# Gates phase: new slots for the key squares, the inverse roots and the unit keys, and finer output saves for the last token tile

A Trainium2 kernel in raw Bass, reviewed for correctness before it was run.

## The reference

~~~python
import math
import jax, jax.numpy as jnp
from jax import lax
import numpy as np
D_MODEL = 1024
BATCH = 1
SEQ = 2048
DEPTH = 1
HEAD_DIM = 64
MIX_WIDTH = D_MODEL
RWKV_WIDTH = MIX_WIDTH // 2
ATTN_WIDTH = MIX_WIDTH - RWKV_WIDTH
RWKV_HEADS = RWKV_WIDTH // HEAD_DIM
ATTN_Q_HEADS = ATTN_WIDTH // HEAD_DIM
ATTN_KV_HEADS = 2
ATTN_GROUP = ATTN_Q_HEADS // ATTN_KV_HEADS
DECAY_LORA = 64
ICLR_LORA = 64
GATE_LORA = 128
N_DIRS = 2
WINDOW = 128
BLOCK = 128
REL_BUCKETS = 32
REL_MAX_DIST = 128
D_FF = ((8 * D_MODEL // 3 + 127) // 128) * 128
CONV_WIDTH = 3
NORM_EPS = 1e-6
LNX_EPS = 64e-5
RWKV_SPLITS = [RWKV_WIDTH, 2 * RWKV_WIDTH, 3 * RWKV_WIDTH,
               3 * RWKV_WIDTH + DECAY_LORA, 3 * RWKV_WIDTH + DECAY_LORA + ICLR_LORA]
RWKV_COLS = 3 * RWKV_WIDTH + DECAY_LORA + ICLR_LORA + GATE_LORA
KV_COLS = ATTN_KV_HEADS * HEAD_DIM
ATTN_COLS = ATTN_WIDTH + 2 * KV_COLS
N_IN = RWKV_COLS + ATTN_COLS
kernel_name = "hybrid_rwkv7_swa_convglu_encoder"
def rms_norm(x, g, eps=NORM_EPS):
    xf = x.astype(jnp.float32)
    y = xf * lax.rsqrt(jnp.mean(xf * xf, axis=-1, keepdims=True) + eps)
    return (y * g.astype(jnp.float32)).astype(x.dtype)
def t5_bucket(rel):
    nb = REL_BUCKETS // 2
    max_exact = nb // 2
    ret = jnp.where(rel > 0, nb, 0)
    n = jnp.abs(rel)
    large = max_exact + (jnp.log(jnp.maximum(n, 1).astype(jnp.float32) / max_exact)
                         / math.log(REL_MAX_DIST / max_exact) * (nb - max_exact)).astype(jnp.int32)
    large = jnp.minimum(large, nb - 1)
    return ret + jnp.where(n < max_exact, n, large)
def rwkv7_step(S, inp):
    r, w, k, v, a, b = inp
    sa = jnp.einsum('dbhvk,dbhk->dbhv', S, a)
    S = S * w[..., None, :] + sa[..., None] * b[..., None, :] + v[..., :, None] * k[..., None, :]
    y = jnp.einsum('dbhvk,dbhk->dbhv', S, r)
    return S, y
def rwkv7_bidir(p, mu_prev, mu_next, w0, w2, a0, a2, g2, k_k, k_a, r_k, lnx_w, lnx_b):
    B, T, _ = p.shape
    H, N, C = RWKV_HEADS, HEAD_DIM, RWKV_WIDTH
    pf = p.astype(jnp.float32)
    prev = jnp.pad(pf, ((0, 0), (1, 0), (0, 0)))[:, :-1]
    nxt = jnp.pad(pf, ((0, 0), (0, 1), (0, 0)))[:, 1:]
    pf = pf + mu_prev * (prev - pf) + mu_next * (nxt - pf)
    r, k, v, xw, xa, xg = jnp.split(pf, RWKV_SPLITS, axis=-1)
    w_raw = w0[:, None, None, :] + jnp.einsum('btr,drc->dbtc', jnp.tanh(xw), w2)
    decay = jnp.exp(-jnp.exp(-jax.nn.softplus(-w_raw) - 0.5))
    iclr = jax.nn.sigmoid(a0[:, None, None, :] + jnp.einsum('btr,drc->dbtc', xa, a2))
    gate = jax.nn.sigmoid(xg) @ g2
    heads = lambda t: t.reshape(t.shape[:-1] + (H, N))
    kk = heads(k * k_k)
    kk = kk * lax.rsqrt(jnp.sum(kk * kk, axis=-1, keepdims=True) + 1e-12)
    kd = k[None] * (1.0 + (iclr - 1.0) * k_a)
    b = heads(iclr) * kk[None]
    def dirs(t):
        t = jnp.stack([t[0], jnp.flip(t[1], axis=1)])
        return jnp.moveaxis(t, 2, 0)
    shared = lambda t: jnp.broadcast_to(t[None], (N_DIRS,) + t.shape)
    xs = (dirs(shared(heads(r))), dirs(heads(decay)), dirs(heads(kd)),
          dirs(shared(heads(v))), dirs(shared(-kk)), dirs(b))
    S0 = jnp.zeros((N_DIRS, B, H, N, N), jnp.float32)
    _, y = lax.scan(rwkv7_step, S0, xs)
    y = jnp.moveaxis(y, 0, 2)
    y = y[0] + jnp.flip(y[1], axis=1)
    mu = jnp.mean(y, axis=-1, keepdims=True)
    var = jnp.mean(jnp.square(y - mu), axis=-1, keepdims=True)
    y = ((y - mu) * lax.rsqrt(var + LNX_EPS)).reshape(B, T, C) * lnx_w + lnx_b
    bonus = jnp.sum(heads(r) * heads(kd[0] + kd[1]) * r_k, axis=-1, keepdims=True) * heads(v)
    return ((y + bonus.reshape(B, T, C)) * gate).astype(p.dtype)
def banded_attention(q, k, v, q_gain, k_gain, rel_bias, sink):
    B, T, _ = q.shape
    nb = T // BLOCK
    q = rms_norm(q.reshape(B, T, ATTN_Q_HEADS, HEAD_DIM), q_gain)
    k = rms_norm(k.reshape(B, T, ATTN_KV_HEADS, HEAD_DIM), k_gain)
    v = v.reshape(B, T, ATTN_KV_HEADS, HEAD_DIM)
    qb = q.reshape(B, nb, BLOCK, ATTN_KV_HEADS, ATTN_GROUP, HEAD_DIM)
    def windows(t):
        tp = jnp.pad(t, ((0, 0), (BLOCK, BLOCK), (0, 0), (0, 0)))
        tp = tp.reshape(B, nb + 2, BLOCK, ATTN_KV_HEADS, HEAD_DIM)
        return jnp.concatenate([tp[:, :-2], tp[:, 1:-1], tp[:, 2:]], axis=2)
    kw, vw = windows(k), windows(v)
    s = jnp.einsum('bnqhgd,bnkhd->bnhgqk', qb, kw).astype(jnp.float32) * (HEAD_DIM ** -0.5)
    q_off = jnp.arange(BLOCK)[:, None]
    k_off = jnp.arange(3 * BLOCK)[None, :] - BLOCK
    rel = k_off - q_off
    bias = rel_bias[t5_bucket(rel)].astype(jnp.float32)
    bias = jnp.transpose(bias, (2, 0, 1)).reshape(ATTN_KV_HEADS, ATTN_GROUP, BLOCK, 3 * BLOCK)
    k_pos = jnp.arange(nb)[:, None] * BLOCK + k_off
    valid = (jnp.abs(rel) <= WINDOW)[None] & ((k_pos >= 0) & (k_pos < T))[:, None, :]
    s = jnp.where(valid[None, :, None, None], s + bias, -jnp.inf)
    sink_l = sink.astype(jnp.float32).reshape(ATTN_KV_HEADS, ATTN_GROUP)[None, None, :, :, None, None]
    m = jnp.maximum(jnp.max(s, axis=-1, keepdims=True), sink_l)
    pr = jnp.exp(s - m)
    denom = jnp.sum(pr, axis=-1, keepdims=True) + jnp.exp(sink_l - m)
    o = jnp.einsum('bnhgqk,bnkhd->bnqhgd', (pr / denom).astype(v.dtype), vw)
    return o.reshape(B, T, ATTN_WIDTH)
def conv_glu(h, w_up, conv_w, conv_b, w_down):
    T = h.shape[1]
    u = h @ w_up
    pad = CONV_WIDTH // 2
    up = jnp.pad(u, ((0, 0), (pad, pad), (0, 0)))
    u = sum(up[:, i:i + T] * conv_w[i] for i in range(CONV_WIDTH)) + conv_b
    g, val = jnp.split(u, 2, axis=-1)
    return (jax.nn.silu(g) * val) @ w_down
def setup_inputs(seed: int = 0) -> dict:
    key = jax.random.key(seed)
    ks = jax.random.split(key, 26)
    L, C = DEPTH, RWKV_WIDTH
    nrm = lambda k, shape, s: jax.random.normal(k, shape, jnp.float32) * s
    return {
        "x": nrm(ks[0], (BATCH, SEQ, D_MODEL), 1.0),
        "g_mix": 1.0 + nrm(ks[1], (L, D_MODEL), 0.02),
        "w_in": nrm(ks[2], (L, D_MODEL, N_IN), D_MODEL ** -0.5),
        "mu_prev": jax.random.uniform(ks[3], (L, RWKV_COLS), jnp.float32, 0.0, 0.5),
        "mu_next": jax.random.uniform(ks[4], (L, RWKV_COLS), jnp.float32, 0.0, 0.5),
        "w0": jax.random.uniform(ks[5], (L, N_DIRS, C), jnp.float32, -6.5, -1.0),
        "w2": nrm(ks[6], (L, N_DIRS, DECAY_LORA, C), 0.1),
        "a0": nrm(ks[7], (L, N_DIRS, C), 0.3),
        "a2": nrm(ks[8], (L, N_DIRS, ICLR_LORA, C), 0.5 * ICLR_LORA ** -0.5),
        "g2": nrm(ks[9], (L, GATE_LORA, C), GATE_LORA ** -0.5),
        "k_k": 0.85 + nrm(ks[10], (L, C), 0.05),
        "k_a": 1.0 + nrm(ks[11], (L, C), 0.05),
        "r_k": nrm(ks[12], (L, RWKV_HEADS, HEAD_DIM), 0.1),
        "lnx_w": 1.0 + nrm(ks[13], (L, C), 0.02),
        "lnx_b": nrm(ks[14], (L, C), 0.01),
        "q_gain": 1.0 + nrm(ks[15], (L, HEAD_DIM), 0.02),
        "k_gain": 1.0 + nrm(ks[16], (L, HEAD_DIM), 0.02),
        "rel_bias": nrm(ks[17], (REL_BUCKETS, ATTN_Q_HEADS), 0.3),
        "sink": nrm(ks[18], (L, ATTN_Q_HEADS), 0.5),
        "w_out": nrm(ks[19], (L, MIX_WIDTH, D_MODEL), MIX_WIDTH ** -0.5),
        "g_ffn": 1.0 + nrm(ks[20], (L, D_MODEL), 0.02),
        "w_up": nrm(ks[21], (L, D_MODEL, 2 * D_FF), D_MODEL ** -0.5),
        "conv_w": nrm(ks[22], (L, CONV_WIDTH, 2 * D_FF), CONV_WIDTH ** -0.5),
        "conv_b": nrm(ks[23], (L, 2 * D_FF), 0.01),
        "w_down": nrm(ks[24], (L, D_FF, D_MODEL), D_FF ** -0.5),
    }
def reference(x, g_mix, w_in, mu_prev, mu_next, w0, w2, a0, a2, g2, k_k, k_a, r_k, lnx_w, lnx_b,
              q_gain, k_gain, rel_bias, sink, w_out, g_ffn, w_up, conv_w, conv_b, w_down):
    for l in range(DEPTH):
        h = rms_norm(x, g_mix[l])
        proj = h @ w_in[l]
        p_rwkv = proj[..., :RWKV_COLS]
        q = proj[..., RWKV_COLS:RWKV_COLS + ATTN_WIDTH]
        k = proj[..., RWKV_COLS + ATTN_WIDTH:RWKV_COLS + ATTN_WIDTH + KV_COLS]
        v = proj[..., RWKV_COLS + ATTN_WIDTH + KV_COLS:]
        y_rwkv = rwkv7_bidir(p_rwkv, mu_prev[l], mu_next[l], w0[l], w2[l], a0[l], a2[l], g2[l],
                             k_k[l], k_a[l], r_k[l], lnx_w[l], lnx_b[l])
        y_attn = banded_attention(q, k, v, q_gain[l], k_gain[l], rel_bias, sink[l])
        x = x + jnp.concatenate([y_rwkv, y_attn], axis=-1) @ w_out[l]
        x = x + conv_glu(rms_norm(x, g_ffn[l]), w_up[l], conv_w[l], conv_b[l], w_down[l])
    return x
_drawn_inputs = setup_inputs
def setup_inputs(seed=0):
    import zlib
    import numpy as np
    out = dict(_drawn_inputs(seed))
    spreads = {}
    factors = {'g_mix': 3.504,
     'w2': 4.276,
     'lnx_w': 28.062,
     'lnx_b': 60.821,
     'q_gain': 8.0,
     'k_gain': 8.0,
     'rel_bias': 7.87,
     'sink': 8.0,
     'g_ffn': 12.647,
     'conv_b': 24.917}
    for name, (base, spread) in spreads.items():
        noise = np.random.default_rng([zlib.crc32(name.encode()), seed]).standard_normal(out[name].shape)
        drawn = base * np.exp(spread * noise) if base else spread * noise
        out[name] = __import__('jax').numpy.asarray(drawn.astype(out[name].dtype))
    for name, factor in factors.items():
        out[name] = (out[name] * factor).astype(out[name].dtype)
    return out
~~~

## The kernel before

This version passed the check below.

Parts that the change does not touch are left out, as marked.

~~~python
from contextlib import ExitStack
import numpy as np
import concourse.bass as bass
from concourse import mybir
ALU = mybir.AluOpType
ACT = mybir.ActivationFunctionType
AX_X = mybir.AxisListType.X
F32 = mybir.dt.float32
F32R = mybir.dt.float32r
P = 128
T = 2048
DM = 1024
KD = DM // P
NT = 512
TN = T // NT
HD = 64
RW = 512
RU = RW // P
R_TILES = 14
AH = 8
L = 64
NCH = T // L
NB = T // P
FT = 22
EPS = 1e-6
LNX_EPS = 64e-5
KAPPA = float(np.exp(-0.5))
NEG = -1e30
CONST_COLS = dict(ident=128, heads_ones=128, all_ones=128)
MASK_COLS = dict(halves=2, both0=128, both1=128, running0=128, running1=128)
# ... lines 31 to 58 left out
def semaphores(nc, ctx, phase, names):
    return {n: ctx.enter_context(nc.semaphore(f"{phase}_{n}")) for n in names}
# ... lines 61 to 67 left out
STEP = 16
BIAS_COPIES = STEP + P // STEP - 1
def first_block(nc, K):
    QK = AH // 2 + 1
    MT = QK + 1
    ITEMS = TN * MT
    SCALE = {3: range(0, 2), 4: range(2, 5), 5: range(5, 8)}
    HIGH = {4: range(0, 4), 5: range(4, 8)}
    with ExitStack() as ctx:
        sb = lambda n, s, t=F32: ctx.enter_context(nc.sbuf_tensor("first_" + n, s, t))
        ps = lambda n, s: ctx.enter_context(nc.psum_tensor("first_" + n, s, F32))
        S = semaphores(nc, ctx, "first", [
# ... lines 80 to 109 left out
        def slots(eng, body):
            for g in range(ITEMS):
                body(g, g // MT, g % MT)
        with nc.Block() as block:
            @block.sync
            def _(sp):
# ... lines 116 to 133 left out
                def body(g, n, m):
                    if g + 2 < ITEMS:
                        load_w(g + 2)
                    if m == 0 and n + 1 < TN:
# ... lines 138 to 147 left out
            def _(pe):
# ... lines 149 to 190 left out
                slots(pe, body)
                turn_v(ITEMS - 1)
            @block.scalar
            def _(act):
# ... lines 195 to 245 left out
                def body(g, n, m):
                    if g + 1 < ITEMS:
                        split(g + 1)
                    if g >= 1:
# ... lines 250 to 258 left out
                slots(act, body)
                copy_v(ITEMS - 1)
            @block.gpsimd
            def _(pool):
# ... lines 263 to 273 left out
                def body(g, n, m):
                    if g + 1 < ITEMS:
                        split(g + 1)
                    if n + 1 < TN and m >= 3:
# ... lines 278 to 322 left out
def attention_block(nc, K):
    HH = AH // 2
    W = 3 * P
    ITEMS = NB * AH
    PB = 2 * HH
    GROUPS = ITEMS // HH
    SCALE, TURN, WEIGH = 5, 7, 9
    with ExitStack() as ctx:
        sb = lambda n, s: ctx.enter_context(nc.sbuf_tensor("attention_" + n, s, F32))
        ps = lambda n, s: ctx.enter_context(nc.psum_tensor("attention_" + n, s, F32))
        S = semaphores(nc, ctx, "attention", [
# ... lines 334 to 347 left out
        ident = K.const("ident")
        items = [(i, i // AH, i % AH) for i in range(ITEMS)]
        def window(b):
            return (P if b == 0 else 0, 2 * P if b == NB - 1 else W)
# ... lines 352 to 362 left out
        def slots(eng, *stages):
            last = max(lag for lag, _ in stages)
            for i in range(ITEMS + last):
                for lag, stage in stages:
                    if 0 <= i - lag < ITEMS:
                        stage(*items[i - lag])
        with nc.Block() as block:
            @block.sync
            def _(sp):
                rows = K.bias_rows
                def load(b):
                    done(sp, "scored", (b - 1) * AH)
                    for j in range(2):
# ... lines 376 to 378 left out
                sp.wait_ge(S["q_zeroed"], 1)
                load(0)
                load(1)
                for a in range(P // STEP):
                    src = bass.AP(rows.tensor, P - 1 + a * (512 - STEP),
                                  [[511, STEP], [BIAS_COPIES * 512, AH], [1, W]])
                    sp.dma_start(bias[a * STEP:(a + 1) * STEP], src).then_inc(S["bias_in"], 16)
                for b in range(NB):
                    if b + 2 < NB:
                        load(b + 2)
                    for j in range(2):
                        sp.wait_ge(S["out_copied"], 2 * b + j + 1)
# ... lines 391 to 503 left out
def rwkv_project_block(nc, K):
    RKV = 3 * RU
    with ExitStack() as ctx:
        sb = lambda n, s, t=F32: ctx.enter_context(nc.sbuf_tensor("rwkv_project_" + n, s, t))
        S = semaphores(nc, ctx, "rwkv_project", ["padded", "keep_a", "keep_set", "w_in", "w_hi", "w_lo"]
# ... lines 509 to 517 left out
        p_proj = ctx.enter_context(nc.psum_tensor("p_rwkv", [P, 2, TN, NT], F32))
# ... lines 519 to 521 left out
        with nc.Block() as block:
            @block.sync
            def _(sp):
                def load(m):
                    sp.dma_start(w[:, :, :].rearrange("p k c -> p (k c)"),
                                 w_dram[:, bass.ds(m, 1), :]).then_inc(S["w_in"], 16)
                load(0)
                sp.wait_ge(S["w_lo"], 1)
                load(1)
                sp.wait_ge(S["lora_in"], 16)
                for d in range(2):
# ... lines 533 to 537 left out
                with sp.Fori(1, RKV // 2 + 1) as i:
                    for b in range(2):
                        sp.wait_ge(S["w_lo"], i * 2 + b)
                        load(i * 2 + b)
                        sp.wait_ge(S[f"mixed2{b}"], i)
                        sp.dma_start(store[:, bass.ds(i * 2 - 2 + b, 1)].rearrange("p m c t -> p (m c) t"),
# ... lines 544 to 550 left out
                    tile(0, b, True, False)
                with eng.Fori(1, R_TILES // 2 - 1) as i:
                    for b in range(2):
                        tile(i, b, False, False)
                for b in range(2):
                    tile(R_TILES // 2 - 1, b, False, True)
            @block.tensor
            def _(pe):
                def tile(g, b, first, last):
                    pe.wait_ge(S["w_lo"], g * 2 + b + 1)
                    for n in range(TN):
                        if not first:
                            pe.wait_ge(S[f"copied{b}"], (g - 1) * TN + n + 1)
                        toks = slice(n * NT, (n + 1) * NT)
                        for k in range(KD):
                            mm = product(pe, p_proj[:, b, n], w_hi[:, b, k], w_lo[:, b, k],
                                         K.h_hi[:, k, toks], K.h_lo[:, k, toks], k == 0, k == KD - 1)
                        mm.then_inc(S[f"projected{b}"], 1)
                pairs(pe, tile)
            @block.scalar
            def _(act):
                def split(m, b):
                    act.wait_ge(S["w_in"], m * 16 + 16)
                    nc.scalar.copy(w_hi[:, b], w[:, :, :]).then_inc(S["w_hi"], 1)
                split(0, 0)
                act.wait_ge(S["padded"], 2)
                act.dma_start(K.lora[:, :, :], K.d["lora"]).then_inc(S["lora_in"], 16)
                def tile(g, b, first, last):
                    if b == 0:
                        if not first:
                            act.wait_ge(S["projected1"], g * TN)
                        split(g * 2 + 1, 1)
                    elif not last:
                        act.wait_ge(S["projected0"], g * TN + TN)
                        split(g * 2 + 2, 0)
                    for n in range(TN):
                        act.wait_ge(S[f"projected{b}"], g * TN + n + 1)
                        if n == 0 and not first:
                            act.wait_ge(S[f"mixed2{b}"], g)
                        nc.scalar.copy(raw[:, b, 1 + n * NT:1 + (n + 1) * NT],
                                       p_proj[:, b, n]).then_inc(S[f"copied{b}"], 1)
                        if last and b == 1 and n == 1:
                            act.wait_ge(S["mixed20"], R_TILES // 2)
                            nc.scalar.activation(K.xw[0:64, :], mix[0:64, 0], ACT.Tanh).then_inc(S["lora_copied"], 1)
                            nc.scalar.copy(K.xw[64:128, :], mix[64:128, 0]).then_inc(S["lora_copied"], 1)
                pairs(act, tile)
            @block.vector
            def _(dve):
                def split(m, b):
                    dve.wait_ge(S["w_hi"], m + 1)
                    nc.vector.tensor_tensor(w_lo[:, b], w[:, :, :], w_hi[:, b].bitcast(F32),
                                            ALU.subtract).then_inc(S["w_lo"], 1)
                split(0, 0)
                for b in range(2):
                    nc.vector.memset(raw[:, b, 0:T + 2:T + 1], 0.0).then_inc(S["padded"], 1)
                nc.vector.tensor_scalar(keep[:, :], mu_p, -1.0, 1.0, ALU.mult, ALU.add).then_inc(S["keep_a"], 1)
                dve.wait_ge(S["keep_a"], 1)
                nc.vector.tensor_tensor(keep[:, :], keep[:, :], mu_n, ALU.subtract).then_inc(S["keep_set"], 1)
                dve.wait_ge(S["keep_set"], 1)
                def tile(g, b, first, last):
                    m = bass.ds(g * 2 + b, 1)
                    if not (last and b):
                        split(g * 2 + b + 1, 1 - b)
                    if last and b:
                        mixed(g, b, m, K.xg, slice(0, T - NT - 1), TN - 1, 1)
                        mixed(g, b, m, K.xg, slice(T - NT - 1, T), TN, 2)
                    else:
                        mixed(g, b, m, mix[:, b], slice(0, T), TN, 1, not first)
                def mixed(g, b, m, to, at, quarters, nth, reused=False):
                    here, left, right = (slice(at.start + j, at.stop + j) for j in (1, 0, 2))
                    dve.wait_ge(S[f"copied{b}"], g * TN + quarters)
                    if reused:
                        dve.wait_ge(S[f"stored{b}"], g * 16)
                    nc.vector.tensor_scalar(to[:, at], raw[:, b, here], keep[:, m], None,
                                            ALU.mult).then_inc(S[f"mixed0{b}"], 1)
                    dve.wait_ge(S[f"mixed0{b}"], g + nth)
                    nc.vector.scalar_tensor_tensor(out=to[:, at], in0=raw[:, b, left], scalar=mu_p[:, m],
                                                   in1=to[:, at], op0=ALU.mult, op1=ALU.add).then_inc(
                        S[f"mixed1{b}"], 1)
                    dve.wait_ge(S[f"mixed1{b}"], g + nth)
                    nc.vector.scalar_tensor_tensor(out=to[:, at], in0=raw[:, b, right], scalar=mu_n[:, m],
                                                   in1=to[:, at], op0=ALU.mult, op1=ALU.add).then_inc(
                        S[f"mixed2{b}"], 1)
                pairs(dve, tile)
        end_phase(nc, S)
GATES = ("csum0", "b1_0", "kd_0", "kk", "csum1", "b1_1", "kd_1")
GATE = {n: slice(RU * j, RU * j + RU) for j, n in enumerate(GATES)}
def gates_block(nc, K):
    CN = NT // L
    TT = NT // P
    ITEMS = 2 * RU
    RAW_AT = {0: 1, ITEMS + 3: 2, 2 * ITEMS + 3: 3}
    ROOTS_AT = {4: 0, ITEMS + 2: 1, 2 * ITEMS - 1: 2, 3 * ITEMS - 1: 3}
    SUMS_AT = {5: 0, ITEMS + 2: 1, 2 * ITEMS - 1: 2, 3 * ITEMS - 1: 3}
    UNIT_AT = {6: 0, ITEMS + 2: 1, 2 * ITEMS - 1: 2, 3 * ITEMS - 1: 3}
    IRING = 9
    with ExitStack() as ctx:
        sb = lambda n, s: ctx.enter_context(nc.sbuf_tensor("gates_" + n, s, F32))
        ps = lambda n, s: ctx.enter_context(nc.psum_tensor("gates_" + n, s, F32))
        S = semaphores(nc, ctx, "gates", [
            "tok_lora", "iclr_lora", "ss", "csum", "sig", "iclr", "sq", "log", "inv", "row", "kk", "b1",
            "ones", "less", "csum_out", "keep", "kd", "kn", "w_in", "k_in0", "k_in1", "saved0", "saved1"])
        lora = K.lora
        tri = sb("tri", [P, 2, P])
        row = sb("row", [P, T])
        keys = sb("keys", [P, 2, CN, RU, L])
        out = sb("out", [P, 2, CN, len(GATES) * RU, L])
        kk = sb("kk", [P, RU, NT])
        inv = sb("inv", [P, RU, NT])
        iclr = sb("iclr", [P, IRING, NT])
        keep = sb("keep", [P, 2, NT])
        sig = sb("sig", [P, 2, RW])
        less = sb("less", [P, RU])
        p_tok = ps("p_tok", [P, 2, RW])
        p_iclr = ps("p_iclr", [P, 2, NT])
        p_csum = ps("p_csum", [P, 2, RU, P])
        p_ss = ps("p_ss", [P, 2, NT])
        by_chunk = lambda ap: ap.rearrange("p (c t) -> p c t", t=L)
        group = lambda name: GATE[name].start
        items = [(n, i, i // RU, i % RU) for n in range(TN) for i in range(ITEMS)]
        def done(eng, name, n):
            if n > 0:
                eng.wait_ge(S[name], n)
        def out_free(eng, n):
            if n >= 2:
                eng.wait_ge(S[f"saved{n % 2}"], 16 * len(GATES) if n % 2 == 0 else 32)
        with nc.Block() as block:
            @block.sync
            def _(sp):
                src = K.rkv.rearrange("c p m t -> p c (m t)")
                dst = K.gates.rearrange("c p m t -> p c (m t)")
                def load(n):
                    sp.dma_start(keys[:, n % 2].rearrange("p c m t -> p c (m t)"),
                                 src[:, n * CN:(n + 1) * CN, RU * L:2 * RU * L]).then_inc(
                        S[f"k_in{n % 2}"], 16)
                load(0)
                load(1)
                for n in range(TN):
                    def save(first, last):
                        at = slice(group(first) * L, (group(last) + RU) * L)
                        sp.dma_start(dst[:, n * CN:(n + 1) * CN, at],
                                     out[:, n % 2, :, group(first):group(last) + RU].rearrange(
                                         "p c m t -> p c (m t)")).then_inc(S[f"saved{n % 2}"], 16)
                    if n == 0:
                        done(sp, "csum_out", RU)
                        save("csum0", "csum0")
                        done(sp, "kd", RU)
                        save("kd_0", "kd_0")
                        done(sp, "kn", 1)
                        save("kk", "kk")
                        done(sp, "csum_out", ITEMS)
                        save("csum1", "csum1")
                        done(sp, "kd", ITEMS)
                        save("kd_1", "kd_1")
                        done(sp, "kk", 1)
                        load(2)
                        done(sp, "b1", RU)
                        save("b1_0", "b1_0")
                        done(sp, "b1", ITEMS)
                        save("b1_1", "b1_1")
                        continue
                    done(sp, "csum_out", n * ITEMS + RU)
                    done(sp, "b1", n * ITEMS + RU)
                    done(sp, "kd", n * ITEMS + RU)
                    done(sp, "kn", n + 1)
                    save("csum0", "kk")
                    done(sp, "csum_out", (n + 1) * ITEMS)
                    done(sp, "b1", (n + 1) * ITEMS)
                    done(sp, "kd", (n + 1) * ITEMS)
                    if n + 2 < TN:
                        done(sp, "kk", n + 1)
                        load(n + 2)
                    save("csum1", "kd_1")
                sp.wait_ge(S["saved0"], 16 * (len(GATES) + 2))
                sp.wait_ge(S["saved1"], 64)
            @block.tensor
            def _(pe):
                def sums(n):
                    done(pe, "sq", n + 1)
                    for u in range(RU):
                        done(pe, "log", (n * RU + u) // 2)
                        pe.matmul(p_ss[:, u % 2], K.const("heads_ones"), inv[:, u], start=True,
                                  stop=True).then_inc(S["ss"], 1)
                def running(g, n, i, d, t):
                    done(pe, "sig", g + 1)
                    done(pe, "csum_out", g - 1)
                    for u in range(RU):
                        mm = pe.matmul(p_csum[:, g % 2, u], sig[:, g % 2, u * P:(u + 1) * P], tri[:, d],
                                       start=True, stop=True)
                    mm.then_inc(S["csum"], 1)
                for g, (n, i, d, j) in enumerate(items):
                    done(pe, "row", n + 1)
                    done(pe, "ones", min(n, 1) + 1)
                    done(pe, "sig", g - 1)
                    at = n * NT + j * P
                    pe.matmul(p_tok[:, g % 2], row[:, at:at + P], lora[:, d], start=True,
                              stop=True).then_inc(S["tok_lora"], 1)
                    done(pe, "iclr", g - 1)
                    pe.matmul(p_iclr[:, g % 2], lora[:, 2 + d, j * P:(j + 1) * P],
                              K.xw[:, n * NT:(n + 1) * NT], start=True, stop=True).then_inc(S["iclr_lora"], 1)
                    if g == 1:
                        pe.wait_ge(S["w_in"], 16)
                    if g >= 1:
                        running(g - 1, *items[g - 1])
                    if g in SUMS_AT:
                        sums(SUMS_AT[g])
                running(len(items) - 1, *items[-1])
            @block.scalar
            def _(act):
                at = columns_at(MASK_COLS)[0]["running0"][0]
                act.dma_start(tri[:, :, :].rearrange("p d t -> p (d t)"),
                              K.d["masks"][:, at:at + 2 * P]).then_inc(S["w_in"], 16)
                def roots(n):
                    for u in range(0, RU, 2):
                        done(act, "ss", n * RU + u + 2)
                        nc.scalar.activation(inv[:, u:u + 2], p_ss[:, :], ACT.Ln, bias=K.vec("tiny")).then_inc(
                            S["log"], 1)
                        done(act, "log", (n * RU + u) // 2 + 1)
                        nc.scalar.activation(inv[:, u:u + 2], inv[:, u:u + 2], ACT.Exp, scale=-0.5).then_inc(
                            S["inv"], 1)
                for g, (n, i, d, j) in enumerate(items):
                    done(act, "tok_lora", g + 1)
                    done(act, "csum", g - 1)
                    nc.scalar.activation(sig[:, g % 2], p_tok[:, g % 2], ACT.Sigmoid).then_inc(S["sig"], 1)
                    done(act, "iclr_lora", g + 1)
                    done(act, "b1", g - IRING + 1)
                    done(act, "keep", g - IRING + 1)
                    nc.scalar.activation(iclr[:, g % IRING], p_iclr[:, g % 2], ACT.Sigmoid,
                                         bias=K.vec("a0", d * RU + j)).then_inc(S["iclr"], 1)
                    if g < TN:
                        nc.scalar.activation(K.xg[:, g * NT:(g + 1) * NT], K.xg[:, g * NT:(g + 1) * NT], ACT.Sigmoid)
                    if g in ROOTS_AT:
                        act.preload_act_table_set("natural_log_exp_and_others")
                        roots(ROOTS_AT[g])
            @block.gpsimd
            def _(pool):
                def raw(n):
                    pool.wait_ge(S[f"k_in{n % 2}"], 16 * (n // 2 + 1))
                    done(pool, "kn", n)
                    for u in range(RU):
                        op = nc.gpsimd.tensor_tensor(
                            by_chunk(kk[:, u]), keys[:, n % 2, :, u, :],
                            K.vec("k_k", u).unsqueeze(2).to_broadcast([P, CN, L]), ALU.mult)
                    op.then_inc(S["kk"], 1)
                    done(pool, "kk", n + 1)
                    nc.gpsimd.tensor_tensor(inv[:, :, :], kk[:, :, :], kk[:, :, :], ALU.mult).then_inc(S["sq"], 1)
                raw(0)
                for g, (n, i, d, u) in enumerate(items):
                    if g in RAW_AT:
                        raw(RAW_AT[g])
                    done(pool, "iclr", g + 1)
                    done(pool, "kn", n + 1)
                    out_free(pool, n)
                    nc.gpsimd.tensor_tensor(out[:, n % 2, :, group(f"b1_{d}") + u, :], by_chunk(iclr[:, g % IRING]),
                                            out[:, n % 2, :, group("kk") + u, :], ALU.mult).then_inc(S["b1"], 1)
            @block.vector
            def _(dve):
                nc.vector.memset(row[64:128, 0:NT], 1.0).then_inc(S["ones"], 1)
                nc.vector.tensor_scalar(less[:, :], K.vec("k_a"), -1.0, 1.0, ALU.mult, ALU.add).then_inc(
                    S["less"], 1)
                def copy_row(n):
                    at = slice(n * NT, (n + 1) * NT)
                    nc.vector.tensor_copy(row[0:64, at], K.xw[0:64, at]).then_inc(S["row"], 1)
                def unit(n):
                    out_free(dve, n)
                    for u in range(RU):
                        done(dve, "inv", (n * RU + u) // 2 + 1)
                        op = nc.vector.tensor_tensor(out[:, n % 2, :, group("kk") + u, :], by_chunk(kk[:, u]),
                                                     by_chunk(inv[:, u]), ALU.mult)
                    op.then_inc(S["kn"], 1)
                def times_k(g, n, i, d, u):
                    done(dve, "keep", g + 1)
                    nc.vector.tensor_tensor(out[:, n % 2, :, group(f"kd_{d}") + u, :],
                                            by_chunk(keep[:, g % 2]), keys[:, n % 2, :, u, :],
                                            ALU.mult).then_inc(S["kd"], 1)
                def sums_out(g, n, i, d, t):
                    done(dve, "csum", g + 1)
                    chunks = P // L
                    nc.vector.tensor_copy(
                        out[:, n % 2, t * chunks:(t + 1) * chunks, GATE[f"csum{d}"], :],
                        p_csum[:, g % 2].rearrange("p u (c t) -> p c u t", t=L)).then_inc(S["csum_out"], 1)
                dve.wait_ge(S["less"], 1)
                copy_row(0)
                for g, (n, i, d, u) in enumerate(items):
                    if g == 1:
                        nc.vector.memset(row[64:128, NT:], 1.0).then_inc(S["ones"], 1)
                        for m in range(1, TN):
                            copy_row(m)
                    if i == 0:
                        dve.wait_ge(S[f"k_in{n % 2}"], 16 * (n // 2 + 1))
                    done(dve, "iclr", g + 1)
                    done(dve, "kd", g - 1)
                    nc.vector.tensor_scalar(keep[:, g % 2], iclr[:, g % IRING], K.vec("k_a", u), less[:, u:u + 1],
                                            ALU.mult, ALU.add).then_inc(S["keep"], 1)
                    times_k(g, n, i, d, u)
                    sums_out(g, n, i, d, u)
                    if g in UNIT_AT:
                        unit(UNIT_AT[g])
        end_phase(nc, S)
def recurrence_block(nc, K):
    LAG = 8
    RING = LAG + 1
    GROUP = 4
    NG = NCH // GROUP
    BL = 32
    PARTS = (0.31, 0.62, 0.93, 1.0)
    SLOTS = range(-LAG - 1, NCH)
    live = lambda c: 0 <= c < NCH
    TURNS = 3
    turns = lambda c: range(max(0, (c + LAG) * TURNS), min(NCH // 2, (c + LAG + 1) * TURNS))
    with ExitStack() as ctx:
        def sb(n, *s):
            return [ctx.enter_context(nc.sbuf_tensor(f"rec_{n}{d}", [P, *s], F32)) for d in range(2)]
        def one(n, *s):
            return ctx.enter_context(nc.sbuf_tensor("rec_" + n, [P, *s], F32))
        S = {}
        for n in ("in_even", "in_odd", "v_even", "v_odd", "y_even", "y_odd", "raw_even", "raw_odd", "kept_even",
# ... lines 868 to 871 left out
            S[n] = [ctx.enter_context(nc.semaphore(f"rec_{n}{d}")) for d in range(2)]
        G = {n: ctx.enter_context(nc.semaphore("rec_" + n)) for n in
             ("init", "dec_set", "mask_in", "turned", "solved", "returned", "step", "eye_zero", "eye_set", "first_quarter_in")}
        INIT = 6 + 2 * 4
# ... lines 876 to 890 left out
        H = sb("H", 2, RU, L)
        ys = sb("ys", 2, RU, L)
        Z = sb("Z", RU, L)
        side = sb("side", RU, L)
        low = sb("low", RU, L)
        E = one("E", 2 * GROUP * RU, BL)
        W = one("W", BL, BL)
        V = one("V", BL, BL)
# ... lines 899 to 904 left out
        bank = [[ctx.enter_context(nc.psum_tensor(f"rec_bank{j}{d}", [P, RU, P], F32)) for j in range(4)]
# ... lines 906 to 908 left out
        GROUPS = (("csum", "b1", "kd", "kk"), ("kk", "csum", "b1", "kd"))
        FIRST = (0, 3)
# ... lines 911 to 915 left out
        HALVES = [slice(0, 64), slice(64, 128)]
        DIRS = range(2)
# ... lines 918 to 948 left out
        with nc.Block() as block:
            @block.sync
            def _(sp):
                gat_dram = K.gates.rearrange("c p m t -> p c (m t)")
                rkv_dram = K.rkv.rearrange("c p m t -> p c (m t)")
                def load(f):
                    for d in DIRS:
                        done(sp, "ar", d, f - 1)
# ... lines 957 to 981 left out
                def first_quarter():
# ... lines 983 to 987 left out
                    for d in DIRS:
# ... lines 989 to 991 left out
                        sp.dma_start(mix_keys(K, d).rearrange("p c m t -> p c (m t)"),
                                     gat_dram[:, chunks, cols.start * L:cols.stop * L]).then_inc(
                            G["first_quarter_in"], 16)
                load(0)
                sp.dma_start(masks[:, :], K.d["masks"][:, 0:mask_at["running0"][0]]).then_inc(G["mask_in"], 16)
                load(1)
                for r in range(2):
                    load_raw(r)
                for c in SLOTS:
                    if c + LAG + 2 >= 2 and live(c + LAG + 2):
                        load(c + LAG + 2)
                    for r in turns(c):
                        if r + 2 < NCH // 2:
# ... lines 1005 to 1022 left out
            def _(pe):
# ... lines 1024 to 1080 left out
                def tok_part(c, d):
                    done(pe, "v_copied", d, NCH // 2)
                    done(pe, "tok_copied", d, c)
                    B = bank[d][3].rearrange("p u (j t) -> p u j t", j=2)
# ... lines 1085 to 1199 left out
            def _(pool):
                tt = nc.gpsimd.tensor_tensor
                def keys(f, d):
                    done(pool, "grow", d, f + 1)
                    done(pool, "y", d, f - RING + 1)
                    tt(bt[d][:, f % RING], given(d, f, "b1"), grow[d][:, f % 2], ALU.mult).then_inc(S["b"][d], 1)
                    tt(kt[d][:, f % RING], given(d, f, "kd"), grow[d][:, f % 2], ALU.mult).then_inc(S["k"][d], 1)
                for d in DIRS:
                    nc.gpsimd.memset(ring_g[d][:, :, :, 0:BL], 0.0).then_inc(G["init"], 1)
# ... lines 1209 to 1218 left out
            def _(dve):
                tt = nc.vector.tensor_tensor
                half = lambda j: mask_of("halves")[:, j:j + 1]
                STEPS = 2 * (BL - 1)
# ... lines 1223 to 1228 left out
                def scaled(f, d):
                    done(dve, "dec", d, f + 1)
                    done(dve, "y", d, f - RING + 1)
                    nc.vector.scalar_tensor_tensor(out=ar[d][:, f % RING, :, 0:L], in0=given(d, f, "kk"),
                                                   scalar=-1.0, in1=dec[d][:, :, 2 * d:2 * d + L],
                                                   op0=ALU.mult, op1=ALU.mult)
# ... lines 1235 to 1321 left out
def mix_block(nc, K):
    CN = NT // L
    EARLY = 6
    LATE = 2
    SLOTS = TN * KD
    with ExitStack() as ctx:
        sb = lambda n, s, t=F32: ctx.enter_context(nc.sbuf_tensor("mix_" + n, s, t))
        ps = lambda n, s: ctx.enter_context(nc.psum_tensor("mix_" + n, s, F32))
        S = semaphores(nc, ctx, "mix", [
            "g2_in", "w_in0", "w_in1", "w_hi", "w_lo", "y_in", "k_in", "v_in", "a_in", "x_in0", "x_in1", "x_in2",
            "saved0", "saved1", "saved2", "both", "key0", "mean", "centred", "squared", "key1",
            "square_mean", "dot", "gate", "log", "inv", "norm0", "bonus", "with_bonus", "gated", "hi", "lo",
            "used", "summed", "added", "x_squared", "gathered", "total", "total_root", "total_inv",
# ... lines 1335 to 1354 left out
        ORDER = list(range(RU, KD)) + list(range(RU))
# ... lines 1356 to 1360 left out
        AHEAD = (TN - 1) * KD + 1
# ... lines 1362 to 1378 left out
        with nc.Block() as block:
            @block.sync
            def _(sp):
# ... lines 1382 to 1444 left out
                for b in range(3):
                    sp.wait_ge(S[f"saved{b}"], 16 * len(range(b, SLOTS, 3)))
            @block.tensor
            def _(pe):
                ones = K.const("heads_ones")
                def mean(g, n, u):
                    done(pe, "both", g + 1)
                    done(pe, "centred", g)
                    pe.matmul(by_chunk(p_mean[:, :]), ones, y[:, 0, :, u], start=True, stop=True).then_inc(
                        S["mean"], 1)
                def sums(g, n, u):
                    done(pe, "squared", g + 1)
                    done(pe, "log", g)
# ... lines 1458 to 1487 left out
                for s in slots:
                    if s >= 0:
                        project(s)
                    stage(s, mean)
                    stage(s - 1, sums)
                    if s > KD and s % KD == 1:
                        norm(s // KD - 1)
# ... lines 1495 to 1570 left out
            def _(pool):
                tt = nc.gpsimd.tensor_tensor
                def sums(g, n, u):
                    done(pool, "y_in", 32 * (n + 1))
                    tt(y[:, 0, :, u], y[:, 0, :, u], y[:, 1, :, u], ALU.add).then_inc(S["both"], 1)
# ... lines 1576 to 1592 left out
                for s in slots:
                    stage(s + 1, sums)
                    for k in ahead(s, 1):
                        if k % 4 < 2:
# ... lines 1597 to 1688 left out
def up_block(nc, K):
    with ExitStack() as ctx:
        sb = lambda n, s, t=F32: ctx.enter_context(nc.sbuf_tensor("up_" + n, s, t))
# ... lines 1692 to 1694 left out
        S = semaphores(nc, ctx, "up", by_dve + by_act + by_pe + [
# ... lines 1696 to 1708 left out
        EARLY, LATE = slice(0, T - NT - 1), slice(T - NT - 1, T)
# ... lines 1710 to 1714 left out
        with nc.Block() as block:
            @block.sync
            def _(sp):
                sp.sem_inc(S["saved"], 16)
                sp.sem_inc(S["w_in"], 32)
                def load(item):
                    sp.dma_start(w[:, :, :].rearrange("p k c -> p (k c)"),
                                 w_dram[:, bass.ds(item, 1), :]).then_inc(S["w_in"], 16)
# ... lines 1723 to 1733 left out
                def first():
                    load_x(TN - 1)
                    for half in range(2):
                        sp.wait_ge(S["w_lo"], half + 2)
                        load(half + 2)
                    store(0, False)
                def body(j, last):
                    if not last:
                        for half in range(2):
                            sp.wait_ge(S["w_lo"], j * 2 + half + 2)
                            load(j * 2 + half + 2)
                    store(j, last)
                    if last:
# ... lines 1747 to 1897 left out
def down_block(nc, K):
    SLOTS = FT // 2
    with ExitStack() as ctx:
        sb = lambda n, s, t=F32: ctx.enter_context(nc.sbuf_tensor("down_" + n, s, t))
        S = semaphores(nc, ctx, "down", [f"w_in{k}" for k in range(FT)] + [f"act_in{k}" for k in range(SLOTS)]
# ... lines 1903 to 1911 left out
        p_d = ctx.enter_context(nc.psum_tensor("down_p", [P, KD, NT], F32))
# ... lines 1913 to 2006 left out
VECS = dict(eps=1, g_mix=KD, g_ffn=KD, mu_prev=R_TILES, mu_next=R_TILES, q_gain=1, k_gain=1, k_k=RU, k_a=RU,
            r_k=RU, lnx_w=RU, lnx_b=RU, w0=2 * RU, a0=2 * RU, sink=AH, tiny=1, ln_eps=1,
            conv_w=3 * 2 * FT, conv_b=2 * FT)
def build(nc, d, out):
    K = Kit()
# ... lines 2012 to 2017 left out
    K.bias_rows = nc.dram_tensor("bias_rows", [AH, BIAS_COPIES, 512], F32, kind=d["_scratch"]).ap()
    K.rkv = nc.dram_tensor("rkv_chunks", [NCH, P, 3 * RU, L], F32, kind=d["_scratch"]).ap()
    K.gates = nc.dram_tensor("gate_chunks", [NCH, P, len(GATES) * RU, L], F32, kind=d["_scratch"]).ap()
    K.q_dram = nc.dram_tensor("q_dram", [P, AH // 2, T], F32, kind=d["_scratch"]).ap()
    K.v_chunks = nc.dram_tensor("v_chunks", [NCH, P, RU * L], F32, kind=d["_scratch"]).ap()
    K.attn_out = nc.dram_tensor("attn_out", [P, RU, T], F32, kind=d["_scratch"]).ap()
    K.y_dirs = nc.dram_tensor("y_dirs", [2, NCH, P, RU * L], F32, kind=d["_scratch"]).ap()
    K.x2_dram = nc.dram_tensor("x2_dram", [KD, P, T], F32, kind=d["_scratch"]).ap()
    K.act_out = nc.dram_tensor("act_out", [FT, P, T], F32, kind=d["_scratch"]).ap()
    with ExitStack() as ctx:
        sb = lambda n, s: ctx.enter_context(nc.sbuf_tensor(n, s, F32))
# ... lines 2029 to 2034 left out
def phases(nc, K):
    hold = lambda n, s, t=F32, side="left": nc.sbuf_tensor(n, s, t, side=side)
# ... lines 2037 to 2059 left out
    with (hold("up_w_hi", [P, 2, KD, P], F32R) as K.up_hi, hold("h2_hi", later, F32R) as K.h_hi,
          hold("h2_lo", later, F32R) as K.h_lo, hold("up_w", [P, 2, KD, P]) as K.up_w,
          hold("up_con", [P, 2, T]) as K.up_con, nc.psum_tensor("up_p", [P, 2, TN, NT], F32) as K.up_p):
# ... lines 2063 to 2069 left out
def kernel(**inputs):
# ... lines 2071 to 2115 left out
    for name, a in laid.items():
        a = _np.ascontiguousarray(a)
        arrays[f"in_{name}"] = a
        d[name] = nc.dram_tensor(f"in_{name}", a.shape, _mybir.dt.from_np(a.dtype), kind="ExternalInput").ap()
    out = nc.dram_tensor("out_dram", (KD, 128, T), _mybir.dt.float32, kind="ExternalOutput").ap()
# ... lines 2121 to 2124 left out
~~~

## The change

The change rearranges the gates phase so that the pool engine starts each tile's squares at the tile boundary, while the inverse square roots and unit keys come later in the item stream, where their inputs are ready. One table, `ROOTS_AT`, now drives both the PE sums and the ScalarE roots. The last token tile is saved group by group, as the first already is, so that little output is left to store after the last compute. The final wait on `saved1` is raised to match the larger number of stores.

~~~diff
--- before.py
+++ after.py
@@ -638,12 +638,11 @@
 def gates_block(nc, K):
     CN = NT // L
     TT = NT // P
     ITEMS = 2 * RU
-    RAW_AT = {0: 1, ITEMS + 3: 2, 2 * ITEMS + 3: 3}
-    ROOTS_AT = {4: 0, ITEMS + 2: 1, 2 * ITEMS - 1: 2, 3 * ITEMS - 1: 3}
-    SUMS_AT = {5: 0, ITEMS + 2: 1, 2 * ITEMS - 1: 2, 3 * ITEMS - 1: 3}
-    UNIT_AT = {6: 0, ITEMS + 2: 1, 2 * ITEMS - 1: 2, 3 * ITEMS - 1: 3}
+    RAW_AT = {0: 1, ITEMS: 2, 2 * ITEMS: 3}
+    ROOTS_AT = {ITEMS - 1: 0, ITEMS + 4: 1, 2 * ITEMS + 3: 2, 3 * ITEMS + 3: 3}
+    UNIT_AT = {ITEMS: 0, ITEMS + 5: 1, 2 * ITEMS + 4: 2, 3 * ITEMS + 4: 3}
     IRING = 9
     with ExitStack() as ctx:
         sb = lambda n, s: ctx.enter_context(nc.sbuf_tensor("gates_" + n, s, F32))
         ps = lambda n, s: ctx.enter_context(nc.psum_tensor("gates_" + n, s, F32))
@@ -690,24 +689,29 @@
                         at = slice(group(first) * L, (group(last) + RU) * L)
                         sp.dma_start(dst[:, n * CN:(n + 1) * CN, at],
                                      out[:, n % 2, :, group(first):group(last) + RU].rearrange(
                                          "p c m t -> p c (m t)")).then_inc(S[f"saved{n % 2}"], 16)
-                    if n == 0:
-                        done(sp, "csum_out", RU)
+                    if n in (0, TN - 1):
+                        ends = n * ITEMS + RU, (n + 1) * ITEMS
+                        done(sp, "csum_out", ends[0])
                         save("csum0", "csum0")
-                        done(sp, "kd", RU)
+                        done(sp, "kd", ends[0])
                         save("kd_0", "kd_0")
-                        done(sp, "kn", 1)
+                        done(sp, "kn", n + 1)
                         save("kk", "kk")
-                        done(sp, "csum_out", ITEMS)
+                        if n == TN - 1:
+                            done(sp, "b1", ends[0])
+                            save("b1_0", "b1_0")
+                        done(sp, "csum_out", ends[1])
                         save("csum1", "csum1")
-                        done(sp, "kd", ITEMS)
+                        done(sp, "kd", ends[1])
                         save("kd_1", "kd_1")
-                        done(sp, "kk", 1)
-                        load(2)
-                        done(sp, "b1", RU)
-                        save("b1_0", "b1_0")
-                        done(sp, "b1", ITEMS)
+                        if n == 0:
+                            done(sp, "kk", 1)
+                            load(2)
+                            done(sp, "b1", ends[0])
+                            save("b1_0", "b1_0")
+                        done(sp, "b1", ends[1])
                         save("b1_1", "b1_1")
                         continue
                     done(sp, "csum_out", n * ITEMS + RU)
                     done(sp, "b1", n * ITEMS + RU)
@@ -721,9 +725,9 @@
                         done(sp, "kk", n + 1)
                         load(n + 2)
                     save("csum1", "kd_1")
                 sp.wait_ge(S["saved0"], 16 * (len(GATES) + 2))
-                sp.wait_ge(S["saved1"], 64)
+                sp.wait_ge(S["saved1"], 16 * (len(GATES) + 2))
             @block.tensor
             def _(pe):
                 def sums(n):
                     done(pe, "sq", n + 1)
@@ -751,10 +755,10 @@
                     if g == 1:
                         pe.wait_ge(S["w_in"], 16)
                     if g >= 1:
                         running(g - 1, *items[g - 1])
-                    if g in SUMS_AT:
-                        sums(SUMS_AT[g])
+                    if g in ROOTS_AT:
+                        sums(ROOTS_AT[g])
                 running(len(items) - 1, *items[-1])
             @block.scalar
             def _(act):
                 at = columns_at(MASK_COLS)[0]["running0"][0]
~~~

## The check

The check is the build for the chip, then a run in the instruction-level simulator with its race detector on. The run must end, and the outputs must be finite and agree with the reference within bounds. The ways it can end:

A. it passes
B. a data race: two accesses to the same memory (SBUF, PSUM or DRAM) that nothing orders, a PSUM bank conflict among them
C. a semaphore race: a wait that different increments can meet, or an increment or clear that is not ordered with a wait and can change what the wait sees
D. deadlock or hang: instructions wait on each other for ever, whether the build finds the cycle, the simulator stops, or the run times out
E. NaN or inf turns up in an output or on the way
F. wrong values: finite, but they differ from the reference by more than the check allows
G. a read of memory that was never written or still holds another tile's data, or an access out of bounds
H. the build refuses the kernel: no space, an operand or instruction that the hardware rules do not allow, or a check of the builder such as low-precision accumulation
I. the chip stops the program with an error

## The review, before the run

With `TN = 4` and `ITEMS = 8`, g runs from 0 to 31. The tables become RAW {0:1, 8:2, 16:3}, ROOTS {7:0, 12:1, 19:2, 27:3} and UNIT {8:0, 13:1, 20:2, 28:3}.

**Reuse of `out` (least trust).** `out[:, n % 2]` has two halves. Tile 2 overwrites tile 0's half, and tile 3 overwrites tile 1's. SP's save DMAs read the halves; `times_k` and `sums_out` (DVE), `unit` (DVE) and the b1 product (pool) write them.

The only guard is `out_free`, which waits on `saved0` or `saved1`. DVE calls it only inside `unit(n)`. `times_k` waits on `keep`, and `sums_out` waits on `csum`.
- Before the change, `unit(2)` ran at the end of g=15 and `unit(3)` at the end of g=23. Both came just ahead of the first `kd`/`csum` write of their tile, so the call guarded those writes too.
- Now `unit(2)` runs at the end of g=20 and `unit(3)` at the end of g=28. DVE writes `kd_0`/`csum0` for g=16..19 and part of `kd_1`/`csum1` at g=20 before any wait on `saved0`. The same holds for g=24..28 and `saved1`.

Could another wait order these writes?
- `iclr` at g=16 means ACT saw `b1` >= 8, from pool items of tile 0. Pool's own `out_free` for tile 2 comes at pool g=16, which reaches DVE only through `iclr` at g=25.
- `k_in0` >= 32 means load(2) has landed. SP issued it after the tile 0 saves of `csum0`, `kd_0`, `kk`, `csum1` and `kd_1`, but never waited for them. The Trainium skill's DMA page says completion is not FIFO per issuing engine.
- Even with FIFO granted, g=28 stays open. It writes `kd_1` and `csum1` of half 1, and tile 1's `save("csum1", "kd_1")` is issued after load(3). Pool's `out_free(3)` needs `kn` >= 4, which comes from that same late `unit(3)`.

So DMA reads and DVE writes of the same SBUF bytes have no order. In time the saves probably finish first, but no wait says so.

**`saved1` thresholds.** `out_free(3)` waits for 32, meant as tile 1's two saves. The new tile 3 branch issues `save("csum0", "csum0")` at `csum_out` >= 28 and `kd_0` at `kd` >= 28. Both are reached after DVE g=27, before `unit(3)` has waited. One tile 1 save plus tile 3's first save also makes 32, so the wait is ambiguous. It comes later than the unguarded writes. `saved0` is sound: tile 2's saves need `kn` >= 3.

**Totals.** `saved0` gets 7+2 saves and `saved1` gets 2+7, so both reach 144 = `16 * (len(GATES) + 2)`. Every tile 3 group is saved exactly once.

**Deadlock.**
- Pool's raw(1) at g=0 needs `unit(0)` at DVE g=8, which needs `iclr` 9. ACT g=8 waits for `b1` >= 0, so `IRING = 9` is just enough.
- raw(2) needs DVE g=13, so ACT waits for at most `b1` 5, which tile 0 supplies.
- raw(3) needs DVE g=20, so `b1` 12, which tile 1 supplies.
- `unit(3)` needs `b1` 20, which tile 2 supplies.
- load(2) and load(3) do not depend on later units. No cycle found.

**`kk`, `inv`, `p_ss`.** raw(n) waits for `kn` >= n, so the previous unit has finished reading. sums(n) waits for `sq` and for `log` before reusing a bank. The roots wait for `ss`, and the units wait for `inv`. All are safe at the new slots.

**`keys`.** Reloads still wait for `kk` and for the tile's full `kd` count. Safe.

**`iclr`, `keep`, `sig`, `p_csum` rings.** Their waits are unchanged and count correctly.

**Numerics, shapes, uninitialised reads.** The arithmetic and slices are the same. b1 still waits for `kn` before reading `kk` from `out`. Nothing new.

Chances: A 13%, B 71%, C 11%, D 2%, E 0.5%, F 1%, G 0.5%, H 0.5%, I 0.5%.

Forecast: B

## The result

The version failed with a data race.

~~~text
RaceCondition: Single-core race (core 0)
WRITE(gates_out) without proper synchronization with prior op READ(gates_out) that updates gates_saved1 to 32, but this WRITE only waited on gates_saved1 >= 16 since its last clear or decrement (32 increments before that are not counted). The prior op is SDMA packets on HWDGE queue of SP (qSPDynamicHW) engines 0,1,2,3,4,5,6,7,8,9,10,11,12,13,14,15 (#228 on engine 0).
Prior Instruction I-5744 :  SP DMACopy out=[dt.float32@gate_chunks_set+1836032:[[1792, 128], [229376, 8], [1, 768]]] in=[dt.float32@gates_out_set+15360:[[28672, 128], [1792, 8], [1, 768]]] queue=qSPDynamicHW mode=Copy oob_is_err=True cce_op=AluOpType.bypass single_packet=False ant_dge_precooked=True  update:S[gates_saved1]+=16
Current Instruction I-6814 : DVE TensorTensor wait:S[gates_keep]>=29 out=[dt.float32@gates_out_set+15872:[[28672, 128], [1792, 8], [1, 64]]] in=[dt.float32@gates_keep_set:[[1024, 128], [1, 512]], dt.float32@gates_keys_set+2048:[[4096, 128], [256, 8], [1, 64]]] op=AluOpType.mult  update:S[gates_kd]++1
~~~

## The repair

A later version passed the same check. Against the failing version:

~~~diff
--- before.py
+++ after.py
@@ -835,18 +835,19 @@
                         p_csum[:, g % 2].rearrange("p u (c t) -> p c u t", t=L)).then_inc(S["csum_out"], 1)
                 dve.wait_ge(S["less"], 1)
                 copy_row(0)
                 for g, (n, i, d, u) in enumerate(items):
                     if g == 1:
                         nc.vector.memset(row[64:128, NT:], 1.0).then_inc(S["ones"], 1)
                         for m in range(1, TN):
                             copy_row(m)
                     if i == 0:
+                        out_free(dve, n)
                         dve.wait_ge(S[f"k_in{n % 2}"], 16 * (n // 2 + 1))
                     done(dve, "iclr", g + 1)
                     done(dve, "kd", g - 1)
                     nc.vector.tensor_scalar(keep[:, g % 2], iclr[:, g % IRING], K.vec("k_a", u), less[:, u:u + 1],
                                             ALU.mult, ALU.add).then_inc(S["keep"], 1)
                     times_k(g, n, i, d, u)
                     sums_out(g, n, i, d, u)
                     if g in UNIT_AT:
                         unit(UNIT_AT[g])
~~~

## Why

**What the tool names.** The write waits for `gates_keep` >= 29. `times_k` waits with `done(dve, "keep", g + 1)`, so this is g = 28, which with `ITEMS` = 8 is tile n = 3, i = 4, d = 1, u = 0.

The addresses agree. One half of `out` is 8 × 28 × 64 = 14336 elements per partition, and 15872 − 14336 = 1536 = 24 × 64. That is the start of `kd_1` in half 1.

The prior operation reads from 15360 = 14336 + 16 × 64, the start of `csum1`, in runs of 768 = 12 × 64 elements. On the DRAM side, 1836032 = 8 × 229376 + 1024, so it starts at chunk 8. This is tile 1's `save("csum1", "kd_1")`, the second of tile 1's two saves. It raises `saved1` to 32. Tile 3's `kd_1` therefore overwrites bytes that tile 1's save may still be reading.

**Why the order was lost.** On DVE, the wait for a free half of `out` sits only inside `unit`, as `out_free(dve, n)`. `times_k` and `sums_out` write the same half without it. In the earlier version `UNIT_AT` placed `unit(2)` at the end of g = 15 and `unit(3)` at the end of g = 23, each just before the first item of its tile. The wait thus covered the whole tile by position. The changed table has `2 * ITEMS + 4: 2, 3 * ITEMS + 4: 3`, which is g = 20 and g = 28. `unit(3)` now runs after `times_k` and `sums_out` of g = 24 to 28.

No other wait helps at g = 28:
- `iclr` >= 29 carries nothing later from pool than `b1` >= 20, whose last such item (g = 19) belongs to tile 2 and waited on `saved0`.
- `k_in1` >= 32 shows that load(3) has landed. SP issues load(3) between tile 1's first and second saves, so it can vouch for the first only.

That would explain both the "only waited on gates_saved1 >= 16" and why g = 24 to 27, which overwrite `csum0` and `kd_0`, were not reported. It would also explain tile 2: load(2) comes after all four tile 0 saves whose groups include `csum` or `kd`. The tool does not state the rule by which it credits these waits, so this part is inference.

**The repair.** The added `out_free(dve, n)` under `if i == 0:` makes DVE wait for `saved0` >= 112 at g = 16 and `saved1` >= 32 at g = 24, before its first write of that tile to `out`. This is a wait on the completion count of the very DMAs that read the buffer, so it cures the fault.

It also makes 32 unambiguous. Tile 3's first save needs `csum_out` >= 28, which DVE reaches only after passing the new wait. Pool's own `out_free` follows `kn` >= 4, which is later still. The call inside `unit` remains and is now already satisfied.

**Not part of the fault.** The split saves of the last tile, the final wait of 144 on `saved1`, the merging of `SUMS_AT` into `ROOTS_AT` and the new `RAW_AT` are unchanged in the passing version.

**Not settled.** No report shows whether the 32 on `saved1` in the failing version would also have been flagged as a semaphore race. The remark about 32 increments "not counted" is not explained by the lines printed.

## On a chip

Nothing in the code holds g = 28 back until tile 1's second save has finished reading, so on a chip part of tile 1's `csum1` or `kd_1` in `gate_chunks` could be stored with tile 3's values, with no error raised. The save moves 128 × 8 × 768 × 4 = 3,145,728 bytes, about 9 µs by the SWDGE fit on the Trainium skill's page "DMA: Bandwidth & Descriptors", but no chip run shows whether it is still in flight by then. The missing order rests on the code and the tool message; actual corruption is not run.

## The review in hindsight

The review was right, and it named the item. The deciding step was to ask which calls guard DVE's writes to `out`, to see that `out_free` is called "only inside `unit(n)`", and to work out the old and new `UNIT_AT` values as 15 and 23 against 20 and 28. It then granted queue order for the sake of argument and still found "g=28 stays open", because tile 1's second save is issued after load(3). That is the race reported.

One real flaw lies in the wider claim. The review treated `kd`/`csum` writes at g = 16 to 20 and g = 24 to 27 as open too, quoting that completion is not FIFO per issuing engine. The hazard there is a DMA read being overwritten. The same Trainium skill page, "DMA: Bandwidth & Descriptors", says that within one queue of one SDMA engine a later descriptor's completion guarantees that an earlier one has finished reading. Saves and loads both have 128 partitions as the slowest dimension, hence 16 engines each. The waits on load(2) and load(3) therefore cover those groups, and the tool did not report them.

## What to carry to other kernels

When a call moves to another slot in a schedule, list the waits inside it and find which other writes relied on them merely by coming later. A buffer-free wait belongs before the first write of each reuse by that engine, not inside one of several writers. A load's completion says nothing about a store issued after it, so compare the issue order on the queue with the exact groups each store reads.
